# A change to a kernel

A Trainium2 kernel in raw Bass. Each change is traced through the code before it is run; then its result is given, and at the end why.

## The inputs

From the reference program:

~~~python
D_MODEL = 1024
BATCH = 1
SEQ = 512
DEPTH = 1
CHUNK = 64
N_META = 16
N_HEADS = 8
HEAD_DIM = 64
V_HEAD_DIM = 2 * HEAD_DIM
ATT_QK = N_HEADS * 2 * HEAD_DIM
ATT_V = N_HEADS * V_HEAD_DIM
CONV_CH = D_MODEL
CONV_K = 31
D_FF = 2816
FFN_CONV_K = 3
QB = 128
NEG_INF = -1e30
IN_COLS = 2 * ATT_QK + ATT_V + 2 * CONV_CH + 2 * D_MODEL
DEPTH_2 = 2
EXPAND = 2
D_MIX = EXPAND * D_MODEL
D_CONV = D_MIX // 2
D_RET = D_MIX - D_CONV
CONV_GROUPS = 8
CONV_K_2 = 3
RET_HEADS = 8
RET_HEAD_DIM = D_RET // RET_HEADS
CHUNK_2 = 128
ROPE_BASE = 10000.0
NORM_EPS = 1e-6
IN_COLS_2 = 4 * D_CONV + 4 * D_RET
_drawn_inputs = setup_inputs
def setup_inputs(seed=0):
    out = dict(first_inputs(seed))
    for name, value in second_inputs(seed + 1).items():
        if name != "x":
            out[name + "_2"] = value
    return out
def setup_inputs(seed=0):
    import zlib
    import numpy as np
    out = dict(_drawn_inputs(seed))
    spreads = {}
    factors = {'conv_ln_b': 3.718}
    for name, (base, spread) in spreads.items():
        noise = np.random.default_rng([zlib.crc32(name.encode()), seed]).standard_normal(out[name].shape)
        drawn = base * np.exp(spread * noise) if base else spread * noise
        out[name] = __import__('jax').numpy.asarray(drawn.astype(out[name].dtype))
    for name, factor in factors.items():
        out[name] = (out[name] * factor).astype(out[name].dtype)
    return out
~~~

## The kernel

This version passes the check below. Parts that the changes do not touch are left out, as marked.

~~~python
import concourse.bass as bass
from concourse import mybir
from contextlib import ExitStack
P = 128
D = 1024
KT = D // P
SEQ = 512
META = 16
T1 = META + SEQ
ROW = 576
LOW = 256
OLD = 14
T2 = T1 - OLD
C2 = 48
CW = 256
NQT = SEQ // P
HD = 64
CHUNK = 64
TAPS = 31
# ... lines 20 to 34 left out
B_GLU, B_ATT, B_CO, B_WO, B_FF, B_LAY = 0, 4, 14, 16, 18, 35
# ... lines 36 to 39 left out
C_DW, C_FW = 0, 256
# ... lines 41 to 43 left out
V_CB, V_LW, V_LB, V_MIX, V_FFN, V_PRE, V_ADD = [C_V + 8 * n for n in range(6)] + [C_V + 56]
# ... lines 45 to 51 left out
BC_MIX, BC_LN, BC_FFN, BC_LAY = range(4)
# ... lines 53 to 56 left out
G_TAPS = 10
A_TAPS = TAPS - G_TAPS
W_FRONT, W_BACK = (64, 0), 64
ON_N, ON_VALUES = 16, -16
def build(nc, io, out):
    fp32, f32r, i32 = mybir.dt.float32, mybir.dt.float32r, mybir.dt.int32
    ALU, ACT, AX = mybir.AluOpType, mybir.ActivationFunctionType, mybir.AxisListType
    ds = bass.ds
# ... lines 65 to 72 left out
    with ctx:
        def sb(name, shape, dt=fp32, at=None):
            return (at or ctx).enter_context(nc.sbuf_tensor(name, shape, dt))
        def sem(name):
            return ctx.enter_context(nc.semaphore(name))
        raw = [sb(f"raw{j}", [P, KT, CW]) for j in range(2)]
        w_hi = [sb(f"w_hi{j}", [P, W_FRONT[j] + KT * CW + W_BACK], f32r) for j in range(2)]
        w_lo = [sb(f"w_lo{j}", [P, W_FRONT[j] + KT * CW + W_BACK], f32r) for j in range(2)]
# ... lines 81 to 87 stand in the diff
        rb = sb("rb", [P, 2, T1])
        var = sb("var", [P, 10])
        pw = sb("pw", [P, 10])
# ... lines 91 to 103 left out
        lams = sb("lams", [1, 4])
# ... lines 105 to 107 left out
        with area:
# ... lines 109 to 129 left out
            with ExitStack() as c:
                sb("conv", [P, KT * (PAD + T1 + T2)], fp32, c)
# ... lines 132 to 138 left out
                ga = sb("ga", [P, KT, T2], fp32, c)
                oT = sb("oT", [P, KT, T2], fp32, c)
# ... lines 141 to 157 left out
            sb("heads", [P, 4 * SEQ + NQT * CW + SEQ + 384 + 256 + 128], fp32, c)
# ... lines 159 to 175 left out
        acc = [ctx.enter_context(nc.psum_tensor(f"acc{j}", [P, 2, 512], fp32)) for j in range(2)]
        sc = ctx.enter_context(nc.psum_tensor("sc", [P, 2, 512], fp32))
        tr = ctx.enter_context(nc.psum_tensor("tr", [P, 2, 512], fp32))
# ... lines 179 to 262 left out
        @block.gpsimd
        def _(pool):
            pool.memset(ident[:, :], 0.0).then_inc(s["const_done"], 1)
# ... lines 266 to 272 stand in the diff
            vectors = [io[n].rearrange("a (t p) -> (a t) p", p=P) for n in
                       ("conv_dw_b", "conv_ln_w", "conv_ln_b", "norm_mix_w", "norm_ffn_w")]
            vectors.append(io["pre_norm_2"].rearrange("a (t p) -> (a t) p", p=P))
# ... lines 276 to 279 left out
            for n in order:
                src = vectors[n]
                pool.dma_start(prow[at_row[n]:at_row[n] + src.shape[0], 4, :], src).then_inc(s["ld_vec"], 16)
# ... lines 283 to 292 left out
            pool.memset(ssum[:, :], 0.0).then_inc(s["mean_all"], 1)
# ... lines 294 to 300 left out
            with pool.Fori(0, 3) as i:
                power(i + ST_HEADS, 10)
                pool.wait_ge(s["conv"], i * (2 * A_TAPS) + (8 * G_TAPS + 2 * A_TAPS))
                for n in range(2):
                    pool.wait_ge(s["mean_all"], i * 2 + n + 1)
                    pool.tensor_tensor(ssum[:, 0:T2], ssum[:, 0:T2], y[:, ds(i * 2 + n, 1), :].rearrange("p o n -> p (o n)"),
                                       ALU.add).then_inc(s["mean_all"], 1)
# ... lines 308 to 327 left out
        def _(pe):
            def tile(j, jj, f, b, x_hi_, x_lo_, width, kt=KT, k0=0, start=True, stop=True,
                     ready=None, part=None, bank=0, e=None, c0=0, on=None):
                on = on if on is not None else {0: 0 if width <= 512 else ON_N, OLD: ON_N, C2: 0}[c0]
# ... lines 332 to 366 left out
            def broadcast(r, dsts, meta):
# ... lines 368 to 377 left out
                last.then_inc(s["st_bc"], 1)
            def half_sums(g, c):
                pe.wait_ge(s["ss_full"], 2 * KT + SQ_WHOLE * (g + 1))
# ... lines 381 to 386 left out
            def half_broadcast(r, c):
                pe.wait_ge(s["st_pow"], r + 1)
                for q in range(2):
                    last = pe.matmul(tr[:, c, q * P:(q + 1) * P],
                                     pw[:, 2 * c + q:2 * c + q + 1].to_broadcast([P, P]),
                                     ident[:, :], start=True, stop=True)
                last.then_inc(s["st_bc"], 1)
            def half_step(j, jj, c, k, x_hi_, x_lo_, k0=0, start=False, stop=False):
                cols = slice(c * HALF, (c + 1) * HALF)
                for p, (w, x) in enumerate(((w_hi, x_lo_), (w_hi, x_hi_), (w_lo, x_hi_))):
                    last = pe.matmul(acc[jj][:, c, cols], split_w(w, j, 0)[:, k, jj * P:(jj + 1) * P], x[:, k0 + k, cols],
                                     start=start and p == 0, stop=stop and p == 2)
# ... lines 399 to 405 stand in the diff
                if q >= 2:
                    pe.wait_ge(s["x_done"], q - 1)
                for t in range(KT):
                    if q < NQT:
                        last = pe.transpose(dst[:, t // 4, (t % 4) * P:(t % 4 + 1) * P],
                                            xs[:, q, t * P:(t + 1) * P], ident[:, :])
# ... lines 412 to 428 left out
            last.then_inc(s["st_bc"], 1)
# ... lines 430 to 470 left out
            with pe.Fori(0, 4) as i:
                b1 = i * 2 + B_ATT + 1
                f1 = i * 4 + 2 * B_ATT + 2
                def v_block(q):
# ... lines 475 to 480 left out
                    dst = acc[0][:, q // 2, (q % 2) * CW:(q % 2 + 1) * CW] if q < NQT else acc[1][0:META, 0, 0:CW]
# ... lines 482 to 497 left out
                def scores(uu):
                    hh, kind = uu // 5, KINDS[uu % 5]
                    if uu == 0:
                        pe.wait_ge(evac[0], f1 + 1)
                        pe.wait_ge(evac[1], f1 + 1)
                        pe.wait_ge(s["ya_full"], i * 2 + 2)
# ... lines 504 to 510 stand in the diff
                            pe.matmul(sc[:, m, CHUNK:CHUNK + META], qT[part, hh, META + 3 * P:T1],
                                      kT[part, hh, 512:T1], start=True, stop=True)
                    for m in range(2):
                        part = slice(m * HD, (m + 1) * HD)
                        if kind is None:
                            last = pe.matmul(sc[0:META, m, 0:META], qT[part, hh, 0:META], kT[part, hh, 0:META],
# ... lines 517 to 520 left out
                        last = pe.matmul(sc[:, m, 0:keys], qs, kT[part, hh, 0:keys], start=True, stop=True)
                    last.then_inc(s["s_full"], 1)
                def turn(uu):
                    kind = KINDS[uu % 5]
# ... lines 525 to 531 stand in the diff
                    last = pe.transpose(meta_turned(uu)[:, 0:m], a[0:m, 0:META], ident[0:m, 0:m])
                    for q in range(0 if kind is None else kind + 1):
                        last = pe.transpose(tr[:, 0, q * P:(q + 1) * P], a[:, META + q * P:META + (q + 1) * P],
                                            ident[:, :])
                    last.then_inc(s["at_psum"], 1)
                def weigh(uu):
# ... lines 538 to 546 left out
                    n = 0 if kind is None else kind + 1
                    last = pe.matmul(tr[0:m, 1, 0:P], atm[:, 0:m], vm[:, hc], start=True, stop=n == 0)
                    for q in range(n):
                        last = pe.matmul(tr[:, 1, 0:P], at[:, q * P:(q + 1) * P], v[:, q, hc],
# ... lines 551 to 557 stand in the diff
                            pe.transpose(sc[:, hh, q * P:(q + 1) * P], o_rows[:, hh, q * P:(q + 1) * P], ident[:, :])
                    for hh in range(2):
                        last = pe.transpose(tr[:, 0, hh * META:(hh + 1) * META], o_meta[:, hh * P:(hh + 1) * P],
                                            ident[0:META, 0:META])
# ... lines 562 to 587 left out
            def g_conv(a, b):
                for x in range(a, b):
                    j, jj, k = x // (2 * KT), x // KT % 2, x % KT
# ... lines 591 to 616 stand in the diff
                          ready=("ul_full", 0) if j == 0 else None, steps=None if j else steps_in_turn)
            with pe.Fori(0, 2) as i:
                for j in range(2):
                    chunk(j, i + B_WO, i * 2 + 2 * B_WO + j, n_hi, n_lo, T2, c0=C2,
                          ready=("m_done", 0) if j == 0 else None, steps=None if j else steps_last_late)
            def feed_forward(b0, f0, g0, n, kt, first=False, last=False):
                y_hi, y_lo = (g_hi, g_lo) if last else (n_hi, n_lo)
                def up_pair(i, stats=False):
                    for x, (jj, ks) in enumerate(steps_in_turn(KT)):
# ... lines 626 to 628 left out
                        if stats and x == 3:
                            pe.wait_ge(s["ss_full"], 2 * KT)
# ... lines 631 to 671 left out
            for l in range(LAYERS):
# ... lines 673 to 708 left out
                def head_pair(i, first):
# ... lines 710 to 731 left out
                    def scores_t(hh):
# ... lines 733 to 738 left out
                        for kb in range(NQT):
                            w = SEQ - kb * P
                            dst = scores_at(kb)
                            if not first and kb < NQT - 1:
                                for p, (kx, qx) in enumerate(((rk_hi, rq_lo), (rk_hi, rq_hi), (rk_lo, rq_hi))):
                                    last = pe.matmul(dst, kx[:, hh, kb * P:(kb + 1) * P], qx[:, hh, kb * P:SEQ],
                                                     start=p == 0, stop=p == 2)
                                continue
                            last = pe.matmul(dst, rk[:, hh, kb * P:(kb + 1) * P], rq[:, hh, kb * P:SEQ],
                                             start=True, stop=True)
                        last.then_inc(s["st_psum"], 1)
                    def retain(hh):
# ... lines 751 to 757 stand in the diff
                            for kb in range(q + 1):
                                c = st_at(kb) + (q - kb) * P
                                last = pe.matmul(dst[:, q * P:(q + 1) * P], st[:, c:c + P],
# ... lines 761 to 782 left out
                    for jj in range(2):
                        tile(1, jj, f1 + 5, b1 + 2, s_hi, s_lo, SEQ, bank=1).then_inc(acc_full[jj], 1)
# ... lines 785 to 787 left out
                with pe.Fori(0, 3) as i:
# ... lines 789 to 791 left out
                    for jj in range(2):
                        tile(1, jj, f1 + 3, b1 + 1, s_hi, s_lo, SEQ, bank=1).then_inc(acc_full[jj], 1)
# ... lines 794 to 811 left out
                def ob_turned(q, ts):
                    for t in ts:
                        dst = tr[:, t // 4, :] if q == 2 else acc[t // 4][:, 0, :]
# ... lines 815 to 853 left out
        def one(ap):
            return ap.rearrange("p o n -> p (o n)")
        def pair(a, width=T1, c=0):
            return a[:, :, :].rearrange("p a n -> p (a n)")[:, 512 - LOW + c:512 - LOW + c + width]
        @block.scalar
        def _(act):
# ... lines 860 to 866 left out
            def copy_tile(jj, f, dst, func=ACT.Copy, scale=1.0, src=None):
                act.wait_ge(acc_full[jj], f + 1)
                act.activation(dst, pair(acc[jj]) if src is None else src, func, scale=scale).then_inc(evac[jj], 1)
            def newer(jj, c=OLD):
                return pair(acc[jj], T2, c)
# ... lines 872 to 876 left out
            def rstd(r, srcs, meta):
                act.wait_ge(s["st_bc"], r + 1)
                for n, src in enumerate(srcs):
                    last = act.activation(rb[:, n, 0:SEQ], src[:, 0, :], ACT.Copy)
                    if meta:
                        last = act.activation(rb[:, n, SEQ:T2], src[:, 1, 0:T2 - SEQ], ACT.Copy)
                last.then_inc(s["rb_full"], 1)
# ... lines 884 to 939 left out
            def heads(i, last):
# ... lines 941 to 970 left out
                def copy_o(uu):
                    hh, kind = uu // 5, KINDS[uu % 5]
                    m = META if kind is None else P
                    dst = o_meta[:, hh * P:(hh + 1) * P] if kind is None else o_rows[:, hh, kind * P:(kind + 1) * P]
# ... lines 975 to 991 left out
                for uu in range(2, UNITS):
# ... lines 993 to 1004 left out
                    if uu in (3, 5):
                        jj = (uu - 3) // 2
                        copy_tile(jj, f1 + 1, one(ga[:, ds(i * 2 + jj, 1), :]), ACT.Tanh, scale=0.5,
                                  src=newer(jj))
                    if uu == 6:
                        hi_for(1, b1 + 1, f1 + 3, on=ON_N)
                copy_at(UNITS - 1)
                copy_o(UNITS - 1)
                hi_for(0, b1 + 2, f1 + 4)
# ... lines 1014 to 1033 stand in the diff
                    copy_tile(jj, 2 * B_CO - 1, ga[:, 6 + jj, :], ACT.Tanh, scale=0.5, src=newer(jj))
                if t == 6:
                    hi_for(1, B_CO, 2 * B_CO + 1)
                act.wait_ge(s["t_full"], t + 1)
                if t >= 2:
                    act.wait_ge(s["ul_full"], t - 1)
                act.activation(sq[:, t % 2, 0:T2], nf[:, t % 2, 0:T2], ACT.Silu, scale=par[:, V_LW + t:V_LW + t + 1],
                               bias=par[:, V_LB + t:V_LB + t + 1]).then_inc(s["su_full"], 1)
                act.wait_ge(s["su_full"], t + 1)
                act.activation(m_hi[:, t, C2:C2 + T2], sq[:, t % 2, 0:T2], ACT.Copy).then_inc(s["uh_full"], 1)
            for i in range(2):
                for j in range(2):
# ... lines 1046 to 1048 left out
                    for jj in range(2):
                        t = i * 4 + 2 * j + jj
                        act.wait_ge(s["m_full"], t + 1)
                        act.activation(one(n_hi[:, ds(t, 1), C2:C2 + T2]), nf[:, jj, 0:T2], ACT.Copy).then_inc(s["mh_full"], 1)
            for i in range(2):
                for j in range(2):
                    b, f = i + B_WO + j, i * 2 + 2 * B_WO + j
                    hi_for(1 - j, b, f + 1)
                    for jj in range(2):
                        t = i * 4 + 2 * j + jj
                        act.wait_ge(evac[jj], f + 2)
                        act.activation(one(m_hi[:, ds(t, 1), C2:C2 + T2]), one(h[:, ds(t, 1), OLD:]), ACT.Copy,
                                       scale=par[:, ds(V_FFN + t, 1)]).then_inc(s["nh_full"], 1)
                        act.wait_ge(s["ss_full"], t + (KT - 1))
                        act.activation(sq[:, jj, 0:T2], one(h[:, ds(t, 1), OLD:]), ACT.Square).then_inc(s["sq_full"], 1)
            act.dma_start(cos[0:1, :].bitcast(i32), io["positions_2"]).then_inc(s["ld_pos"], 16)
            def up(b0, f0, g0, n, first=False, y_hi=n_hi):
                def up_pair(i, stats=False):
                    f, tl = i * 2 + f0, i * 2 + g0
                    for j in range(2):
# ... lines 1069 to 1071 left out
                        for jj in range(2):
                            c = tl + (jj + j * FT)
                            act.wait_ge(evac[jj], f + j + 2)
                            act.activation(zy[:, 2 * j + jj, :], z[:, 2 * j + jj, T2 - SEQ:], ACT.Identity,
                                           scale=par[:, ds(c + (C_FW + 2 * 44), 1)],
# ... lines 1077 to 1126 left out
            def project_half(l, c, jj):
# ... lines 1128 to 1134 left out
                act.activation(ob[:, t, cols], acc[jj][:, c, cols], ACT.Copy,
                               scale=par[:, V_ADD + 8 * (l + 1) + t:V_ADD + 8 * (l + 1) + t + 1]).then_inc(
                                   s["oba"] if c == 0 else evac[jj], 1)
            for l in range(LAYERS):
# ... lines 1139 to 1141 left out
                def new_hi(c, ts):
                    for t in ts:
                        act.wait_ge(s["h_full"], l * 2 * KT + c * KT + t + 1)
                        act.activation(s_hi[:, t, c * HALF:(c + 1) * HALF],
                                       h[:, t, META + c * HALF:META + (c + 1) * HALF], ACT.Copy,
                                       scale=par[:, V_PRE + l * 8 + t:V_PRE + l * 8 + t + 1]).then_inc(s["nh_full"], 1)
# ... lines 1148 to 1178 left out
                def head_pair(i, first):
# ... lines 1180 to 1192 left out
                    for jj in range(2):
                        copy_tile(jj, f1 + 2, rv[:, 2 * jj:2 * jj + 2, :].rearrange("p q n -> p (q n)"),
                                  src=acc[jj][:, 0, :])
# ... lines 1196 to 1218 left out
                with act.Fori(0, 4) as i:
# ... lines 1220 to 1222 left out
                    for jj in range(2):
                        act.wait_ge(evac_b[jj], l * 8 + i + 5)
                        act.activation(cy[:, jj, :], cp[:, jj, FPAD:], ACT.Copy,
                                       scale=par[:, ds(l * 24 + i * 2 + (C_C2 + 16 + jj), 1)]).then_inc(s["cy0_full"], 1)
                    hi_for(1, b1 + 1, f1 + 3)
                    hi_for(0, b1 + 2, f1 + 4)
                    for jj in range(2):
                        act.wait_ge(evac[jj], e_l + i * 3 + 16)
                        act.activation(cz[:, jj, :], cz[:, jj, :], ACT.Silu).then_inc(s["cz_silu"], 1)
                    hi_for(1, b1 + 2, f1 + 5)
                    for jj in range(2):
                        act.wait_ge(s["cm_full"], tc + jj + 1)
                        act.activation(one(x_hi[:, ds(i * 2 + jj, 1), :]), nf[:, jj, 0:SEQ],
                                       ACT.Copy).then_inc(s["ch_full"], 1)
                with act.Fori(0, 3) as i:
                    b1, f1 = b_l + i + 16, f_l + i + 32
                    hi(0, b1 + 1, (s["wo_half"], l * 4 + i + 1))
                    for jj in range(2):
                        act.wait_ge(acc_full[jj], f1 + 1)
                        act.wait_ge(s["ss_full"], i * 2 + (2 * KT + SQ_WHOLE * (l + 1) + jj - 1))
                        act.activation(sq[:, jj, 0:SEQ], acc[jj][:, 0, :], ACT.Square).then_inc(s["sq_full"], 1)
                        act.activation(one(ob[:, ds(i * 2 + jj, 1), :]), acc[jj][:, 0, :], ACT.Copy,
                                       scale=par[:, ds(i * 2 + (V_ADD + 8 * (l + 1) + jj), 1)]).then_inc(evac[jj], 1)
                    hi(1, b1 + 1, (acc_full[1], f1 + 1))
            for q in range(NQT):
                act.wait_ge(s["ht_psum"], q + 1)
                act.activation(outs[:, q, :].rearrange("p (a n) -> p a n", a=2), tr[:, :, :], ACT.Copy).then_inc(s["ht_done"], 1)
# ... lines 1250 to 1253 left out
        def _(dve):
            def lo(j, b, kt=KT, on=0):
                dve.wait_ge(hi_full[j], b + 1)
                dve.tensor_tensor(split_w(w_lo, j, on)[:, 0:kt, :], raw[j][:, 0:kt, :],
                                  split_w(w_hi, j, on)[:, 0:kt, :].bitcast(fp32),
                                  ALU.subtract).then_inc(lo_full[j], 1)
            def start_sum(n):
# ... lines 1261 to 1267 stand in the diff
                                  ALU.add).then_inc(s["ss_full"], 1)
            ss_now = [0]
            def mean_square(r, cols, scale, eps):
                dve.wait_ge(s["st_sum"], r + 1)
                dve.tensor_scalar(var[:, 0:cols], sc[:, 0, 0:cols], scale, eps, ALU.mult,
                                  ALU.add).then_inc(s["st_var"], 1)
            def half_mean(r, c):
                dve.wait_ge(s["st_sum"], r + 1)
                dve.tensor_scalar(var[:, 2 * c:2 * c + 2], sc[:, 0, 2 * c:2 * c + 2], 1.0 / D, 1e-6, ALU.mult,
                                  ALU.add).then_inc(s["st_var"], 1)
            def normalise(idx, weight, c0, width):
                dve.wait_ge(s["st_bc"], 1)
                factor = sc[:, :, :].rearrange("p a n -> p (a n)")[:, 512 - META:1024]
                def rest(t):
                    dve.wait_ge(s["nh_full"], idx + (t + 1))
                    dve.tensor_tensor(n_lo[:, t, 0:width], nf[:, t % 2, 0:width],
                                      n_hi[:, t, 0:width].bitcast(fp32), ALU.subtract).then_inc(s["n_full"], 1)
# ... lines 1285 to 1298 left out
            for q in range(NQT + 1):
                src = (sc, tr)[q % 2]
# ... lines 1301 to 1325 left out
            def tap(t, k, before, first=False):
                src = one(u[:, ds(t, 1), k + OLD:k + T1])
                dst = one(y[:, ds(t, 1), :])
# ... lines 1329 to 1332 left out
                    dve.tensor_scalar(dst, src, w, par[:, ds(t + V_CB, 1)], ALU.mult, ALU.add).then_inc(s["conv"], 1)
# ... lines 1334 to 1344 left out
            dve.tensor_reduce(lams[:, 0:2], lamw[:, :].rearrange("p (a n) -> p a n", a=2), AX.X,
                              ALU.add).then_inc(s["lam_s"], 1)
# ... lines 1347 to 1364 left out
            dve.tensor_tensor(lams[:, 2:3], lams[:, 1:2], lams[:, 0:1], ALU.subtract).then_inc(s["lam_d"], 1)
            dve.wait_ge(s["lam_d"], 1)
            dve.tensor_scalar(lams[:, 3:4], lams[:, 2:3], -LAMBDA_INIT, None, ALU.add).then_inc(s["lam_d"], 2)
            with dve.Fori(1, 4) as i:
                glu(i, True)
            lo(1, B_ATT, on=ON_N)
            for jj in range(2):
                dve.wait_ge(evac[jj], 2 * B_ATT + 1)
            early_taps(3, 0, G_TAPS)
            lo(0, B_ATT + 1)
            early_taps(3, G_TAPS, 2 * G_TAPS)
# ... lines 1376 to 1382 stand in the diff
                sm0 = i * SM_STEPS
                steps = [0]
                taps = [0]
                def conv(n):
                    for m in range(taps[0], taps[0] + n):
                        tap(i * 2 + m % 2, A_TAPS - 1 - m // 2,
                            None if m < 2 else i * (2 * A_TAPS) + (8 * G_TAPS + m - 1))
# ... lines 1390 to 1396 left out
                for uu in range(UNITS):
# ... lines 1398 to 1427 left out
                    dve.scalar_tensor_tensor(out=e[0:m, r, 0, 0:end], in0=e[0:m, r, 1, 0:end], scalar=er[0:m, r, 0:1],
                                             in1=e[0:m, r, 0, 0:end], op0=ALU.mult, op1=ALU.add).then_inc(s["a_full"], 1)
# ... lines 1430 to 1435 left out
                for hh in range(2):
                    g_t = one(ga[:, ds(i * 2 + hh, 1), :])
                    dve.wait_ge(evac[hh], f1 + 3)
                    dve.tensor_scalar(g_t, g_t, 1.0, sub_w[:, :], ALU.add, ALU.mult).then_inc(s["gs"], 1)
# ... lines 1440 to 1444 left out
                dve.scalar_tensor_tensor(out=var[:, :], in0=head_ms[:, :], scalar=1e-6, in1=ms[:, :], op0=ALU.mult,
                                         op1=ALU.add).then_inc(s["st_var"], 1)
                conv(3)
                dve.wait_ge(s["st_pow"], i + ST_HEADS + 1)
                for hh in range(2):
                    if hh == 1:
                        dve.tensor_tensor(o_meta[:, 0:2 * P].rearrange("p (h n) -> p h n", n=P),
                                          o_meta[:, 0:2 * P].rearrange("p (h n) -> p h n", n=P),
                                          pw[0:META, 8:10].rearrange("p (h o) -> p h o", o=1).to_broadcast([META, 2, P]),
                                          ALU.mult).then_inc(s["o_scaled"], 1)
                    rows_h = o_rows[:, hh, 0:SEQ].rearrange("p (q n) -> p q n", n=P)
                    dve.tensor_tensor(rows_h, rows_h,
                                      pw[:, 4 * hh:4 * hh + 4].rearrange("p (q o) -> p q o", o=1).to_broadcast([P, NQT, P]),
                                      ALU.mult).then_inc(s["o_scaled"], 1)
                lo(0, b1 + 2)
                conv(2 * A_TAPS - taps[0])
                assert steps[0] == SM_STEPS and taps[0] == 2 * A_TAPS
                dve.wait_ge(s["gs"], i * 2 + 2)
                dve.wait_ge(s["o_turned"], i + 1)
# ... lines 1464 to 1488 stand in the diff
                                  ALU.subtract).then_inc(s["ul_full"], 1)
# ... lines 1490 to 1501 stand in the diff
                    lo(1 - j, i + B_CO + j)
                    for jj in range(2):
                        t = i * 4 + 2 * j + jj
                        dve.wait_ge(acc_full[jj], f + 1)
                        dve.scalar_tensor_tensor(out=nf[:, jj, 0:T2], in0=one(ga[:, ds(t, 1), :]), scalar=1.0,
                                                 in1=pair(acc[jj], T2), op0=ALU.add, op1=ALU.mult).then_inc(evac[jj], 1)
                        dve.wait_ge(evac[jj], f + 2)
                        dve.scalar_tensor_tensor(out=nf[:, jj, 0:T2], in0=nf[:, jj, 0:T2], scalar=0.5,
                                                 in1=one(oT[:, ds(t, 1), :]), op0=ALU.mult,
                                                 op1=ALU.add).then_inc(s["m_full"], 1)
                        dve.wait_ge(s["mh_full"], t + 1)
                        dve.tensor_tensor(one(n_lo[:, ds(t, 1), C2:C2 + T2]), nf[:, jj, 0:T2],
                                          one(n_hi[:, ds(t, 1), C2:C2 + T2]).bitcast(fp32), ALU.subtract).then_inc(s["m_done"], 1)
                    dve.wait_ge(s["m_done"], i * 4 + (2 * j + 2))
            def add_to_h(i, b, f):
                for j in range(2):
                    if i or j:
                        lo(1 - j, b + j)
                    for jj in range(2):
                        h_t = one(h[:, ds(i * 4 + 2 * j + jj, 1), META:])
                        dve.wait_ge(acc_full[jj], f + j + 1)
                        dve.tensor_tensor(h_t, acc[jj][:, j, :], h_t, ALU.add).then_inc(evac[jj], 1)
            with dve.Fori(0, 2) as i:
                for j in range(2):
                    b, f = i + B_WO + j, i * 2 + 2 * B_WO + j
                    lo(1 - j, b)
                    for jj in range(2):
                        h_t = one(h[:, ds(i * 4 + 2 * j + jj, 1), OLD:])
                        dve.wait_ge(acc_full[jj], f + 1)
                        dve.tensor_tensor(h_t, pair(acc[jj], T2), h_t, ALU.add).then_inc(evac[jj], 1)
                    for jj in range(2):
                        t = i * 4 + 2 * j + jj
                        dve.wait_ge(s["nh_full"], t + (KT + 1))
                        dve.scalar_tensor_tensor(out=one(m_lo[:, ds(t, 1), C2:C2 + T2]), in0=one(h[:, ds(t, 1), OLD:]),
                                                 scalar=column(t + V_FFN), in1=one(m_hi[:, ds(t, 1), C2:C2 + T2]).bitcast(fp32),
# ... lines 1537 to 1547 stand in the diff
                        for jj in range(2):
                            dve.wait_ge(acc_full[jj], f + j + 1)
                            dve.tensor_tensor(z[:, 2 * j + jj, :], pair(acc[jj], T2), rb[:, 0, 0:T2], ALU.mult).then_inc(evac[jj], 1)
                        lo(j, i + b0 + 1)
                        for k in (1, 0):
                            for jj in range(2):
# ... lines 1554 to 1558 left out
                                dve.scalar_tensor_tensor(out=zy[:, c, :], in0=z[:, c, k:k + SEQ],
                                                         scalar=par[:, ds(tl + (C_FW + k * 44 + jj + j * FT), 1)],
                                                         in1=zy[:, c, :], op0=ALU.mult, op1=ALU.add).then_inc(s["ff"], 1)
                    for jj in range(2):
                        dve.wait_ge(s["ffs_full"], tl + jj + 1)
                        dve.wait_ge(s["ff"], tl * 4 + 7 + jj)
                        dve.tensor_tensor(nf[:, jj, 0:SEQ], zy[:, jj, :], zy[:, 2 + jj, :], ALU.mult).then_inc(s["g_full"], 1)
                    for jj in range(2):
                        dve.wait_ge(s["gh_full"], tl + jj + 1)
                        dve.tensor_tensor(one(y_lo[:, ds(i * 2 + jj, 1), 0:SEQ]), nf[:, jj, 0:SEQ],
                                          one(y_hi[:, ds(i * 2 + jj, 1), 0:SEQ]).bitcast(fp32),
                                          ALU.subtract).then_inc(s["gl_full"], 1)
# ... lines 1571 to 1630 left out
            for l in range(LAYERS):
# ... lines 1632 to 1682 left out
                def head_pair(i, first):
# ... lines 1684 to 1695 left out
                    def decays(hh):
# ... lines 1697 to 1702 left out
                        for kb in range(NQT):
                            w = SEQ - kb * P
                            src = scores_at(kb)
# ... lines 1706 to 1709 left out
                    def rotated_lo(dst, src, rounded, n):
                        for jj in range(2):
                            dve.wait_ge(s["qkh_full"], l * 12 + i * 4 + n + jj - 3)
                            dve.tensor_tensor(dst[:, jj, :], src[:, jj, :], rounded[:, jj, :].bitcast(fp32),
                                              ALU.subtract).then_inc(s["qkl_full"], 1)
# ... lines 1715 to 1718 left out
                    if first:
                        dve.wait_ge(s["hsq"], l * 2 * KT + 2 * KT)
                        for n in (4, 2):
                            dve.tensor_tensor(h2[:, 0:n, :], h2[:, 0:n, :], h2[:, n:2 * n, :], ALU.add).then_inc(s["hpart"], 1)
                            dve.wait_ge(s["hpart"], l * 2 + (1 if n == 4 else 2))
                        dve.tensor_tensor(ssum[:, 0:SEQ], h2[:, 0, :], h2[:, 1, :], ALU.add).then_inc(s["hsum"], 1)
# ... lines 1725 to 1735 left out
                        dve.wait_ge(acc_full[jj], f1 + 4)
                        dve.tensor_tensor(rk[:, jj, :], acc[jj][:, 0, :], rp[:, :], ALU.mult).then_inc(evac[jj], 1)
                    dve.wait_ge(s["pp"], l * 4 + 4)
# ... lines 1739 to 1745 stand in the diff
                                      ALU.mult).then_inc(s["hv"], 1)
                    dve.wait_ge(s["hv"], l * 4 + i + 1)
                    dve.tensor_scalar(var[:, 0:8], head_ms[:, 0:8], 1.0 / P, 1e-6, ALU.mult, ALU.add).then_inc(s["st_var"], 1)
# ... lines 1749 to 1756 left out
                    for jj in range(2):
                        dve.wait_ge(s["z_silu"], hd0 + jj + 1)
                        dve.wait_ge(s["turned"], hd0 + jj + 1)
                        dve.tensor_tensor(nf[:, jj, 0:SEQ], sc[:, jj, :], rk[:, jj, :], ALU.mult).then_inc(s["ret_full"], 1)
                    for jj in range(2):
                        x_t = ds(i * 2 + 8 + jj, 1)
                        dve.wait_ge(s["reth_full"], hd0 + jj + 1)
                        dve.tensor_tensor(one(x_lo[:, x_t, :]), nf[:, jj, 0:SEQ], one(x_hi[:, x_t, :]).bitcast(fp32),
                                          ALU.subtract).then_inc(s["ret_done"], 1)
# ... lines 1766 to 1771 left out
                dve.tensor_tensor(rb[:, 0, 0:SEQ], rp[:, :], rp[:, :], ALU.mult).then_inc(s["rp2"], 1)
                with dve.Fori(0, 4) as i:
# ... lines 1774 to 1776 left out
                    for jj in range(2):
                        dve.wait_ge(acc_full[jj], f1 + 1)
                        dve.tensor_tensor(cc[:, jj, :], acc[jj][:, 0, :], rb[:, 0, 0:SEQ], ALU.mult).then_inc(evac[jj], 1)
# ... lines 1780 to 1784 left out
                    for k in (1, 0):
                        for jj in range(2):
# ... lines 1787 to 1790 left out
                            dve.scalar_tensor_tensor(out=cy[:, jj, :], in0=cp[:, jj, k:k + SEQ],
                                                     scalar=par[:, ds(l * 24 + i * 2 + (C_C2 + 8 * k + jj), 1)],
                                                     in1=cy[:, jj, :], op0=ALU.mult, op1=ALU.add).then_inc(s["cconv"], 1)
# ... lines 1794 to 1805 left out
                    for jj in range(2):
                        dve.wait_ge(s["cz_silu"], tc + jj + 1)
                        dve.tensor_tensor(nf[:, jj, 0:SEQ], cy[:, jj, :], cz[:, jj, :], ALU.mult).then_inc(s["cm_full"], 1)
                    lo(1, b1 + 2)
                    for jj in range(2):
                        x_t = ds(i * 2 + jj, 1)
                        dve.wait_ge(s["ch_full"], tc + jj + 1)
                        dve.tensor_tensor(one(x_lo[:, x_t, :]), nf[:, jj, 0:SEQ], one(x_hi[:, x_t, :]).bitcast(fp32),
                                          ALU.subtract).then_inc(s["c_done"], 1)
                    dve.wait_ge(s["c_done"], tc + 2)
                with dve.Fori(0, 3) as i:
                    b1 = b_l + i + 16
                    lo(0, b1 + 1)
                    for jj in range(2):
# ... lines 1820 to 1826 stand in the diff
                half_mean(BC_END + c, c)
                dve.wait_ge(s["st_pow"], ST_END + c + 1)
                for q in (2 * c, 2 * c + 1):
                    dve.wait_ge(s["ht_done"], q + 1)
                    dve.wait_ge(s["ot_psum"], q + 1)
                    for a in range(2):
                        dve.scalar_tensor_tensor(out=outs[:, q, a * SEQ:(a + 1) * SEQ],
                                                 in0=tr[:, a, :] if q == 2 else acc[a][:, 0, :], scalar=pw[:, q:q + 1],
                                                 in1=outs[:, q, a * SEQ:(a + 1) * SEQ], op0=ALU.mult,
                                                 op1=ALU.add).then_inc(s["o_cp"], 1)
# ... lines 1837 to 1864 left out
~~~

## The check

Each version is built for the chip and then run in the instruction-level simulator with its race detector on. The run must end, and the outputs must be finite and agree with the reference within bounds. A version can fail by a data race, a semaphore race, a deadlock, NaN or inf, wrong values, a read of memory that it has not written, or a refusal by the build. The simulator fills memory that was never written with NaN and refuses most reads of bytes that still belong to an earlier tile.

## Change 1, to the kernel above

~~~diff
--- before.py
+++ after.py
@@ -81,7 +81,7 @@
         h = sb("h", [P, KT, T1])
         par = sb("par", [P, 640])
         ident = sb("ident", [P, P])
-        ones = sb("ones", [P, 1])
+        ones = sb("ones", [P, 2])
         ssum = sb("ssum", [P, T1])
         sq = sb("sq", [P, 2, T1])
         nf = sb("nf", [P, 2, T1])
@@ -266,7 +266,8 @@
             pool.wait_ge(s["const_done"], 1)
             pool.affine_select(out=ident[:, :], in_=ident[:, :], compare_op=ALU.not_equal, fill=1.0, base=0,
                                pattern=[[-1, P]], channel_multiplier=1).then_inc(s["const_done"], 1)
-            pool.memset(ones[:, :], 1.0).then_inc(s["const_done"], 1)
+            pool.memset(ones[:, 0:1], 1.0).then_inc(s["const_done"], 1)
+            pool.memset(ones[:, 1:2], 1.0 / D).then_inc(s["const_done"], 1)
             pool.memset(minus_half[:, :], -0.5).then_inc(s["const_done"], 1)
             pool.memset(u[:, :, 0:PAD], 0.0).then_inc(s["pads_done"], 1)
             order = (3, 0, 1, 2, 4, 5, 6, 7, 8)
@@ -399,7 +400,7 @@
                 return last
             for j in range(2):
                 pe.sem_inc(evac[j], 1)
-            pe.wait_ge(s["const_done"], 4)
+            pe.wait_ge(s["const_done"], 5)
             for q in range(NQT + 1):
                 dst = (sc, tr)[q % 2]
                 pe.wait_ge(ld_x[q], 16)
@@ -504,7 +505,7 @@
                     else:
                         pe.wait_ge(s["e_full"], unit0 + uu)
                     if kind is None:
-                        pe.wait_ge(s["const_done"], 4)
+                        pe.wait_ge(s["const_done"], 5)
                     if kind is None:
                         for m in range(2):
                             part = slice(m * HD, (m + 1) * HD)
@@ -525,7 +526,7 @@
                     a = e[:, uu % 2, 0]
                     m = META if kind is None else P
                     if kind is None:
-                        pe.wait_ge(s["const_done"], 4)
+                        pe.wait_ge(s["const_done"], 5)
                     pe.wait_ge(s["a_full"], unit0 + uu + 1)
                     if kind == 3:
                         pe.wait_ge(s["o_full"], unit0 + uu)
@@ -551,7 +552,7 @@
                                          start=False, stop=q == n - 1)
                     last.then_inc(s["o_psum"], 1)
                 def back():
-                    pe.wait_ge(s["const_done"], 4)
+                    pe.wait_ge(s["const_done"], 5)
                     for hh in range(2):
                         pe.wait_ge(s["o_scaled"], i * 3 + 2 * hh + 1)
                         for q in range(NQT):
@@ -591,26 +592,19 @@
                     last = tile(j, jj, 2 * B_CO - 2 + j, B_CO - 1, n_hi, n_lo, T2, part=[k], c0=OLD, on=ON_N if j else 0)
                     if k == KT - 1:
                         last.then_inc(acc_full[jj], 1)
+            g_conv(0, 4)
+            pe.wait_ge(s["mean_all"], KT + 1)
+            for bank, c, n, at_ in ((0, 0, LOW, 512 - LOW), (1, LOW, T2 - LOW, 0)):
+                last = pe.matmul(tr[:, bank, at_:at_ + n], ones[:, 1:2].to_broadcast([P, P]), ssum[:, c:c + n],
+                                 start=True, stop=True)
+            last.then_inc(s["mean_bc"], 1)
+            g_conv(4, 21)
             pe.wait_ge(s["ya_full"], 2 * 4 + 2)
-            g_conv(0, 2)
-            pe.wait_ge(s["mean_all"], KT + 1)
-            for q, c in enumerate([q * P for q in range(NQT)] + [T2 - P]):
-                last = pe.matmul(sc[:, 0, q:q + 1], ssum[:, c:c + P], ones[:, 0:1], start=True, stop=True)
-            last.then_inc(s["mean_sum"], 1)
-            g_conv(2, 4)
-            pe.wait_ge(s["mean_v"], 1)
-            for q in range(NQT + 1):
-                dst = tr[:, 0, q * P:(q + 1) * P] if q < NQT else tr[:, 1, 0:T2 - SEQ]
-                rhs = ident[:, :] if q < NQT else ident[:, P - (T2 - SEQ):P]
-                last = pe.matmul(dst, var[:, q:q + 1].to_broadcast([P, P]), rhs, start=True, stop=True)
-            last.then_inc(s["mean_bc"], 1)
-            g_conv(4, 17)
             pe.wait_ge(s["ss_full"], KT)
             token_sums(ST_LN, [ssum], T2 - P)
-            g_conv(17, 20)
-            pe.wait_ge(s["mean_full"], 1)
+            g_conv(21, 23)
             broadcast(ST_LN, [tr], T2 - SEQ)
-            g_conv(20, 32)
+            g_conv(23, 32)
             with pe.Fori(0, 2) as i:
                 for j in range(2):
                     chunk(j, i + B_CO, i * 2 + 2 * B_CO + j, m_hi, u_lo, T2, c0=C2,
@@ -751,7 +745,7 @@
                         dst = ret_at(hh)
                         pe.wait_ge(s["st_full"], hd0 + hh + 1)
                         if hh == 0:
-                            pe.wait_ge(s["rb_full"], BC_LAY + l)
+                            pe.wait_ge(s["rb_full"], BC_LAY - 1 + l)
                             pe.wait_ge(evac[0], e1 + 3)
                             pe.wait_ge(evac[1], e1 + 3)
                         for q in range(NQT):
@@ -1014,20 +1008,21 @@
             with act.Fori(0, 3) as i:
                 heads(i, False)
             heads(3, True)
+            act.activation(lams[0:1, 0:1], ones[0:1, 0:1], ACT.Silu)
             def g_conv(j, f, t):
                 for jj in range(2):
                     act.wait_ge(s["ya_full"], t + jj + 3)
                     copy_tile(jj, f, ga[:, t + jj, :], ACT.Tanh, scale=0.5, src=newer(jj))
             g_conv(1, 2 * B_CO - 3, 2)
             hi_for(1, B_CO - 1, 2 * B_CO - 1, on=ON_N)
-            act.wait_ge(s["mean_bc"], 1)
-            act.activation(rb[:, 1, 0:SEQ], tr[:, 0, :], ACT.Copy)
-            act.activation(rb[:, 1, SEQ:T2], tr[:, 1, 0:T2 - SEQ], ACT.Copy).then_inc(s["mean_full"], 1)
+            def gate(jj):
+                act.wait_ge(s["ya_full"], 4 + jj + 3)
+                copy_tile(jj, 2 * B_CO - 2, ga[:, 4 + jj, :], ACT.Tanh, scale=0.5, src=newer(jj))
             for t in range(KT):
                 square(0, t, y[:, t, :], (s["xc_full"], t + 1), width=T2, first=t < 2)
-            g_conv(0, 2 * B_CO - 2, 4)
+                if t in (3, 6):
+                    gate(t // 4)
             hi_for(0, B_CO, 2 * B_CO)
-            rstd(BC_LN, [tr], 1)
             for t in range(KT):
                 if t in (1, 3):
                     jj = t // 2
@@ -1261,7 +1256,8 @@
                 dve.memset(ssum[:, :], 0.0).then_inc(s["ss_zero"], 1)
             def add_square(n, t, wait, j, width=T2):
                 dve.wait_ge(wait[0], wait[1])
-                dve.wait_ge(s["ss_zero"], ss_now[0])
+                if ss_now[0]:
+                    dve.wait_ge(s["ss_zero"], ss_now[0])
                 if ss_now[0] > 1 or not isinstance(t, int) or t:
                     dve.wait_ge(s["ss_full"], n + t)
                 dve.tensor_tensor(ssum[:, 0:width], ssum[:, 0:width], sq[:, j, 0:width],
@@ -1376,7 +1372,7 @@
             dve.wait_ge(s["lam_full"], 1)
             dve.tensor_copy(neg_lam[:, :], sc[:, 1, 0:1]).then_inc(s["ya_full"], 2)
             dve.wait_ge(s["ya_full"], 2)
-            with dve.Fori(0, 4) as i:
+            def heads(i, last):
                 b1 = i * 2 + B_ATT + 1
                 f1 = i * 4 + 2 * B_ATT + 2
                 unit0 = i * UNITS
@@ -1464,25 +1460,31 @@
                 for hh in range(2):
                     o_t, g_t = one(oT[:, ds(i * 2 + hh, 1), :]), one(ga[:, ds(i * 2 + hh, 1), :])
                     dve.tensor_tensor(o_t[:, 0:T2 - SEQ], tr[:, 0, hh * META + OLD:(hh + 1) * META], g_t[:, 0:T2 - SEQ], ALU.mult)
+                if last:
+                    dve.wait_ge(s["conv"], 8 * G_TAPS + 8 * A_TAPS)
+                    for n in (KT - 2, KT - 1):
+                        dve.wait_ge(s["mean_all"], n + 1)
+                        dve.tensor_tensor(ssum[:, 0:T2], ssum[:, 0:T2], y[:, n, :], ALU.add).then_inc(s["mean_all"], 1)
+                for hh in range(2):
+                    o_t, g_t = one(oT[:, ds(i * 2 + hh, 1), :]), one(ga[:, ds(i * 2 + hh, 1), :])
                     dve.tensor_tensor(o_t[:, T2 - SEQ:], sc[:, hh, :], g_t[:, T2 - SEQ:], ALU.mult).then_inc(s["ya_full"], 1)
-            dve.wait_ge(s["conv"], 8 * G_TAPS + 8 * A_TAPS)
-            for n in (KT - 2, KT - 1):
-                dve.wait_ge(s["mean_all"], n + 1)
-                dve.tensor_tensor(ssum[:, 0:T2], ssum[:, 0:T2], y[:, n, :], ALU.add).then_inc(s["mean_all"], 1)
-            dve.wait_ge(s["mean_sum"], 1)
-            dve.tensor_scalar(var[:, 0:5], sc[:, 0, 0:5], 1.0 / D, None, ALU.mult).then_inc(s["mean_v"], 1)
-            start_sum(1)
-            ss_now[0] = 1
-            lo(1, B_CO - 1, on=ON_N)
-            dve.wait_ge(s["mean_full"], 1)
+            with dve.Fori(0, 3) as i:
+                heads(i, False)
+            heads(3, True)
+            mean, inverse = pair(tr, T2), tr[:, :, :].rearrange("p a n -> p (a n)")[:, 0:T2]
+            dve.wait_ge(s["mean_bc"], 1)
             for t in range(KT):
-                dve.tensor_tensor(y[:, t, :], y[:, t, :], rb[:, 1, 0:T2], ALU.subtract).then_inc(s["xc_full"], 1)
-                if t:
+                dve.tensor_tensor(y[:, t, :], y[:, t, :], mean, ALU.subtract).then_inc(s["xc_full"], 1)
+                if t == 2:
+                    dve.wait_ge(s["sq_full"], 2)
+                    dve.tensor_tensor(ssum[:, 0:T2], sq[:, 0, 0:T2], sq[:, 1, 0:T2], ALU.add).then_inc(s["ss_full"], 2)
+                if t >= 3:
                     add_square(0, t - 1, (s["sq_full"], t), (t - 1) % 2)
+                if t == 3:
+                    lo(1, B_CO - 1, on=ON_N)
             add_square(0, KT - 1, (s["sq_full"], KT), 1)
             mean_square(BC_LN, 5, 1.0 / D, 1e-5)
-            lo(0, B_CO)
-            dve.wait_ge(s["rb_full"], BC_LN)
+            dve.wait_ge(s["st_bc"], BC_LN + 1)
             def rest_u(t):
                 dve.wait_ge(s["uh_full"], t + 1)
                 dve.tensor_tensor(u_lo[:, t, C2:C2 + T2], sq[:, t % 2, 0:T2], m_hi[:, t, C2:C2 + T2].bitcast(fp32),
@@ -1490,12 +1492,14 @@
             for t in range(KT):
                 if t >= 2:
                     dve.wait_ge(s["su_full"], t - 1)
-                dve.tensor_tensor(nf[:, t % 2, 0:T2], y[:, t, :], rb[:, 0, 0:T2], ALU.mult).then_inc(s["t_full"], 1)
+                dve.tensor_tensor(nf[:, t % 2, 0:T2], y[:, t, :], inverse, ALU.mult).then_inc(s["t_full"], 1)
+                if t == 1:
+                    lo(0, B_CO)
                 if t:
                     rest_u(t - 1)
             rest_u(KT - 1)
-            start_sum(2)
-            ss_now[0] = 2
+            start_sum(1)
+            ss_now[0] = 1
             for i in range(2):
                 for j in range(2):
                     f = i * 2 + 2 * B_CO + j
@@ -1537,11 +1541,11 @@
                                                  op0=ALU.mult, op1=ALU.subtract).then_inc(s["n_full"], 1)
                         add_square(KT, t, (s["sq_full"], t + (KT + 1)), jj)
             mean_square(BC_FFN, 5, 1.0 / D, 1e-6)
-            start_sum(3)
-            ss_now[0] = 3
+            start_sum(2)
+            ss_now[0] = 2
             def up(b0, f0, g0, n, y_hi=n_hi, y_lo=n_lo):
                 lo(1, b0)
-                dve.wait_ge(s["rb_full"], BC_FFN)
+                dve.wait_ge(s["rb_full"], BC_FFN - 1)
                 with dve.Fori(0, n) as i:
                     f, tl = i * 2 + f0, i * 2 + g0
                     for j in range(2):
@@ -1739,7 +1743,7 @@
                     decays(0)
                     decays(1)
                     lo(0, b1 + 2)
-                    dve.wait_ge(s["rb_full"], BC_LAY + l)
+                    dve.wait_ge(s["rb_full"], BC_LAY - 1 + l)
                     scale_z(0)
                     dve.wait_ge(s["ret"], hd0 + 2)
                     dve.tensor_tensor(head_ms[:, 0:8], es[:, :, :].rearrange("p a n -> p (a n)"), pp2[:, :],
@@ -1820,7 +1824,7 @@
                         n = 2 * KT + SQ_WHOLE * (l + 1) + jj
                         dve.wait_ge(s["sq_full"], i * 2 + (n + 1))
                         dve.wait_ge(s["ss_full"], i * 2 + n)
-                        dve.wait_ge(s["ss_zero"], l + 4)
+                        dve.wait_ge(s["ss_zero"], l + 3)
                         dve.tensor_tensor(ssum[:, 0:SEQ], ssum[:, 0:SEQ], sq[:, jj, 0:SEQ], ALU.add).then_inc(s["ss_full"], 1)
                     lo(1, b1 + 1)
             for c in range(2):
~~~

### Trace

**Step 1, the hunks.**
- `ones` grows to [P, 2]. Pool fills column 1 with 1/D and adds one `const_done` increment.
- Four PE waits on `const_done` go from 4 to 5.
- PE mean block: the sums into `sc` and the broadcast of `var` are replaced by two matmuls into `tr`. `g_conv` is re-cut, and the `ya_full` and `mean_full` waits move or go.
- `rb_full` waits in PE and DVE drop by one. `rstd(BC_LN)` goes from ACT.
- ACT: a dummy Silu writes `lams[0:1, 0:1]`. The f=26 gate moves into the square loop.
- `add_square` skips the `ss_zero` wait when `ss_now` is 0.
- DVE `heads` becomes a function with its last trip peeled. The `mean_all` adds move in before the `sc` reads.
- DVE reads `mean` and `inverse` from `tr`. `lo(1)` and `lo(0)` move. One `start_sum` goes, and `ss_zero` counts drop by one.

**Step 2, constants.** Increments are ident memset 1, affine_select 2, ones 3, ones 4, minus_half 5, so a wait of 5 is reachable. Could a Pool reader of `minus_half` in unseen lines still wait at 4? `power` works on `var`, which DVE first produces after waiting for PE's `x_full`, and PE has passed `pe.wait_ge(s["const_done"], 5)` by then. That chain orders it.

**Step 3, mean matmuls.** T2 = 528 - 14 = 514 and LOW = 256. Bank 0 takes columns 256..511 from `ssum[:, 0:256]`. Bank 1 takes 0..257 from `ssum[:, 256:514]`. `pair(tr, T2)` is flat 256..769, the same 514 words. Each matmul stays in one bank, under 512 columns, with `start=True`. The stationary operand is [P,1] broadcast to [P,P], the same form as `pw[...]` in `half_broadcast`. Contraction over partitions gives sum/1024 on every row. Values agree.

**Step 4, is `tr` free at that write?** `mean_all`: the Pool memset gives 1, three Pool trips of two give 7, DVE's two adds give 9 = KT+1. Those adds follow both DVE reads of `tr[:, 0, hh * META + OLD:...]` on the same strict-FIFO queue, so 9 implies they are done. ACT's reads of `tr` bank 1 by `copy_o` feed `o_rows`, hence `o_scaled`, which `back()` awaited. Free.

**Step 5, can `mean_all` reach 9 without a cycle?** DVE first waits for `conv` >= 80+168 = 248; the last trip's `conv(2 * A_TAPS - taps[0])` and the early taps make 80+4*42 = 248. It then waits for `mean_all` 7. Pool's last trip wants `conv` 2*42+122 = 206, reached at the end of DVE trip 2. No dependence runs back to the peeled trip.

**Step 6, `ya_full` moved behind `g_conv(0, 21)`.** What did it protect? DVE's `tr` reads in trip 3 (step 4), `sc` reads in trip 3, and `ga` tiles 6 and 7. `token_sums` writes `sc` only after `ya_full` 10 = 2 + 4*2. Tiles x=0..20 touch `acc` only. For `ga[:, 6 + jj]`, ACT's copy needs `acc_full[0]` 28, from x=23, and `acc_full[1]` 28, from x=31. Both lie in `g_conv(23, 32)`, after that wait. The gate for `ga[:, 4 + jj]` waits 7 and 8 itself. `tile`'s evac waits are in left-out lines, but f=26 and 27 keep their numbering.

**Step 7, squares.** DVE t=0, 1 subtract, giving `xc_full` 1 and 2. ACT squares both with `first=True`. DVE t=2 waits `sq_full` 2, writes `ssum = sq0 + sq1` and sets `ss_full` to 2. Is the old `ssum` still being read by PE? `dve.wait_ge(s["mean_bc"], 1)` closes that. t=3: `add_square(0, 2, ...)` waits `sq_full` 3 and `ss_full` 2, giving 3. t=7 gives 7, and the final call gives 8 = KT. No memset is needed, since columns 0:514 are overwritten and the sums read up to T2. `square`'s body is left out; the printed sibling wait `t + (KT - 1)` with n=KT suggests `ss_full` >= t-1, and 2 meets t=2 and t=3.

**Step 8, a deadlock around x=16?** It needs `evac[0]` from `gate(0)`, `w_hi[1]` and `w_lo[1]`. `gate(0)` follows square 3, which needs `xc_full` 4; its `acc_full[0]` 27 comes at x=7. `lo(1)` runs on DVE at t=3 after an add needing only `sq_full` 3. `hi_for(1, B_CO - 1, ...)` precedes the squares on ACT. `gate(1)` after square 6 needs x=15. None waits on x=16. x=24 needs `evac[1]` from `gate(1)`, which is done before `sq_full` 8 has its effect on `broadcast` or soon after, independently of PE. It progresses.

**Step 9, `tr` reused for the inverse.** `broadcast(ST_LN, [tr], ...)` overwrites mean columns 256..511 and bank 1 columns 0, 1. It needs the power of `var`, which `mean_square` writes after all eight subtracts; the printed `half_broadcast` shows the `st_pow` wait, while `broadcast`'s own is left out. DVE then waits `st_bc` BC_LN+1 = 2, the value the old `rstd` used. `inverse` is flat 0..513: 512 in bank 0 and two in bank 1, exactly what `rstd` copied. One PSUM input per DVE instruction, so legal. PE has no printed `tr` write until after `ss_full` 2*KT, which follows these reads.

**Step 10, the second loop.** At t=1 `lo(0, B_CO)` needs `hi_full[0]`; ACT issues `hi_for(0, B_CO, ...)` before its own t loop. ACT t=1 needs `acc_full[0]` 28, which PE gives after `broadcast` with no further DVE help. `sq` slots are rewritten after `t_full` 1, past the last add.

**Step 11, counters.** `rb_full` loses its BC_LN increment: FFN becomes 1 = BC_FFN-1, layers 2+l = BC_LAY-1+l. `ss_zero`: the two printed `start_sum` calls give 1 and 2, then l+3. With `ss_now` 1 in the WO loop, t is symbolic, so `not isinstance(t, int)` keeps the `ss_full` wait. Left-out uses of either counter cannot be judged.

**Step 12, `lams` and `heads`.** `lams[0:1, 0:1]` was last read by DVE's subtract, long before ACT finishes `heads(3, True)`; `neg_lam` came from column 3. `ones` was filled before PE passed 5, and ACT follows PE. With i=3 an int, `ds(6, 1)` and the waits are ordinary, as in ACT's own peeled trip.

**Step 13, weighing.** No fault was found. The riskiest new access is PE's mean write into `tr` before `ya_full`; `pe.wait_ge(s["mean_all"], KT + 1)` closes it. Residual risk sits in unseen `rb_full` or `ss_zero` waits. The forecast is a pass.

Verdict before the run: it passes the check (chance of passing: 82 in 100).

### Result

The version passed the check. It also gave the right result on a Trainium2 chip.

## Why change 1 passed

A near version failed with a data race:

~~~text
PsumBankConflict: PSUM bank conflict (core 0): PE WRITE(tr) and the earlier DVE READ(tr) both use PSUM bank 6, partitions 0-31, and nothing orders them: the earlier instruction is DVE instruction #585 and engine PE is only synchronized with DVE instructions through #582.
Prior Instruction I-10758 : DVE TensorTensor out=[dt.float32@oT_set+3598:[[4112, 128], [1, 2]]] in=[dt.float32@tr_set+30:[[1024, 128], [1, 2]], dt.float32@ga_set+3598:[[4112, 128], [1, 2]]] op=AluOpType.mult 
[cut]
~~~

From that version to this one:

~~~diff
--- before.py
+++ after.py
@@ -1456,4 +1456,9 @@
                 conv(2 * A_TAPS - taps[0])
                 assert steps[0] == SM_STEPS and taps[0] == 2 * A_TAPS
+                dve.wait_ge(s["gs"], i * 2 + 2)
+                dve.wait_ge(s["o_turned"], i + 1)
+                for hh in range(2):
+                    o_t, g_t = one(oT[:, ds(i * 2 + hh, 1), :]), one(ga[:, ds(i * 2 + hh, 1), :])
+                    dve.tensor_tensor(o_t[:, 0:T2 - SEQ], tr[:, 0, hh * META + OLD:(hh + 1) * META], g_t[:, 0:T2 - SEQ], ALU.mult)
                 if last:
                     dve.wait_ge(s["conv"], 8 * G_TAPS + 8 * A_TAPS)
@@ -1461,9 +1466,6 @@
                         dve.wait_ge(s["mean_all"], n + 1)
                         dve.tensor_tensor(ssum[:, 0:T2], ssum[:, 0:T2], y[:, n, :], ALU.add).then_inc(s["mean_all"], 1)
-                dve.wait_ge(s["gs"], i * 2 + 2)
-                dve.wait_ge(s["o_turned"], i + 1)
                 for hh in range(2):
                     o_t, g_t = one(oT[:, ds(i * 2 + hh, 1), :]), one(ga[:, ds(i * 2 + hh, 1), :])
-                    dve.tensor_tensor(o_t[:, 0:T2 - SEQ], tr[:, 0, hh * META + OLD:(hh + 1) * META], g_t[:, 0:T2 - SEQ], ALU.mult)
                     dve.tensor_tensor(o_t[:, T2 - SEQ:], sc[:, hh, :], g_t[:, T2 - SEQ:], ALU.mult).then_inc(s["ya_full"], 1)
             with dve.Fori(0, 3) as i:
~~~

The weak place is PE's mean matmul into `tr`. The change moves `pe.wait_ge(s["ya_full"], 2 * 4 + 2)` to after `g_conv(4, 21)`, so that wait no longer separates the write from DVE's reads of `tr[:, 0, hh * META + OLD:(hh + 1) * META]`. What remains is `pe.wait_ge(s["mean_all"], KT + 1)`. Pool's memset and six adds give 7, and DVE's two adds in the `if last:` block give 9. Both `tr` reads are issued before those adds, and VectorE is strict FIFO (skill page), so 9 implies that the reads are done.

The near version had the same semaphores with the reads after the adds. Its message names PE WRITE(tr) against DVE READ(tr) at `tr_set+30`. That is hh = 1, since 16 + 14 = 30, in bank 6, tr's first bank after four of `acc` and two of `sc`. PE was synchronized only through #582, likely the last add; #585 is the hh = 1 read. The two hunks move the reads ahead of the adds. In the kernel before the change, the `ya_full` wait of 10 stood before the mean matmuls and protected these reads.

The rule that engines may not meet unordered in one bank and quadrant comes from the message and the PSUM page, which measures errors and wrong data there. The near version on a chip: not run.

The trace in hindsight. The forecast was right. Step 4 decided it: it found that `mean_all` 9 follows both `tr` reads on DVE's queue, and the near message shows that exact order missing. Recounted: 1 + 6 + 2 = 9; `conv` 80 + 168 = 248 and Pool's last 206; mean columns 256..769; `ss_full` 2, 3, up to 8; `acc_full` 27 and 28 at x = 7, 15, 23, 31. One clause of step 8 is wrong, without effect on the verdict: `gate(1)` is not independent of PE, since it waits for x=15, and it is not done "soon after", since ACT issues it before square 7, so `sq_full` 8 already implies it. 

Step 4's `copy_o` source, step 6's `evac` waits, step 7's body of `square`, step 9's `st_pow` wait in `broadcast`, and step 11's unseen uses of `rb_full` and `ss_zero` rested on left-out lines. The pass settles them for the simulator's checks; the separate chip run gave the right result.

To carry over. When a change moves a wait later so that PE may overwrite a PSUM bank sooner, find the semaphore that still guards the write and check that every earlier access of that bank by another engine is issued before the compute instruction whose increment meets it (not a nop's increment), on the same in-order engine, or is otherwise ordered by waits, as ACT's reads were through `o_scaled`.
